# A change to a kernel

A Trainium2 kernel in Tile for eight cores. Each change is traced through the code before it is run; then its result is given, and at the end why.

## The inputs

From the reference program:

~~~python
D_MODEL = 1024
BATCH = 1
SEQ = 256
DEPTH = 1
CHUNK = 64
N_MEM = 256
A_HEADS = 8
A_HEAD_DIM = 64
KV_RANK = 128
IDX_HEADS = 8
IDX_DIM = 32
TOPK_MAX = 256
Q_BLOCK = 128
CONV_CH = 512
CONV_WIDTH = 31
C_HEADS = 4
C_HEAD_DIM = 128
N_BRANCH = 3
N_EXPERTS = 32
TOP_K = 4
D_EXPERT = 1024
SWIGLU_LIMIT = 7.0
SWIGLU_ALPHA = 1.702
MOE_BLOCK = 256
LN_EPS = 1e-5
NEG_INF = -1e30
A_SCALE = A_HEAD_DIM ** -0.5
IDX_SCALE = (IDX_HEADS * IDX_DIM) ** -0.5
C_SCALE = C_HEAD_DIM ** -0.5
DN_ALPHA = (2 * DEPTH) ** 0.25
DN_BETA = (8 * DEPTH) ** -0.25
SPLITS = (A_HEADS * A_HEAD_DIM, KV_RANK, IDX_HEADS * IDX_DIM, IDX_DIM, IDX_HEADS,
          2 * CONV_CH, C_HEADS * C_HEAD_DIM, N_BRANCH * D_MODEL)
D_IN = sum(SPLITS)
kernel_name = 'hybrid_dsa_conformer_memory_moe_deepnorm'
_first_inputs = setup_float32
~~~

The reference program's inputs, by name, type and shape, before any split over the cores:

~~~text
x: bfloat16 [1, 256, 1024]
mem: bfloat16 [1, 256, 1024]
ln0_g: bfloat16 [1024]
ln0_b: bfloat16 [1024]
w_in: bfloat16 [1, 1024, 5544]
b_in: bfloat16 [1, 5544]
kv_norm_g: bfloat16 [1, 128]
w_uk: bfloat16 [1, 8, 128, 64]
w_uv: bfloat16 [1, 8, 128, 64]
w_o_a: bfloat16 [1, 512, 1024]
w_dw: bfloat16 [1, 31, 512]
b_dw: bfloat16 [1, 512]
conv_ln_g: bfloat16 [1, 512]
conv_ln_b: bfloat16 [1, 512]
w_pw2: bfloat16 [1, 512, 1024]
b_pw2: bfloat16 [1, 1024]
w_mem_k: bfloat16 [1, 1024, 512]
w_mem_v: bfloat16 [1, 1024, 512]
w_o_c: bfloat16 [1, 512, 1024]
w_out: bfloat16 [1, 1024, 1024]
b_out: bfloat16 [1, 1024]
ln1_g: bfloat16 [1, 1024]
ln1_b: bfloat16 [1, 1024]
w_router: bfloat16 [1, 1024, 32]
b_router: bfloat16 [1, 32]
w1: bfloat16 [1, 32, 1024, 2048]
b1: bfloat16 [1, 32, 2048]
w2: bfloat16 [1, 32, 1024, 1024]
b2: bfloat16 [1, 32, 1024]
ln2_g: bfloat16 [1, 1024]
ln2_b: bfloat16 [1, 1024]
~~~

## The kernel

This version passes the check below.

~~~python
import numpy as np
import ml_dtypes
import concourse.bass as bass
from concourse import mybir
C8 = ("core_a", "core_b", "hbm")
BF = mybir.dt.bfloat16
F32 = mybir.dt.float32
ALU = mybir.AluOpType
ACTF = mybir.ActivationFunctionType
AX = mybir.AxisListType
RG = [list(range(8))]
NB = 2.0 ** 0.25
EPS = 1e-5
A_SCALE = 64 ** -0.5
C_SCALE = 128 ** -0.5
BIG = 1e30
NE, NL = 4, 4
DEPTH = 1 << 20
O_QA, O_CKV, O_QI, O_KI, O_WI, O_GLU, O_QC, O_GATE = 0, 512, 640, 896, 928, 936, 1960, 2472
def input_shard_spec():
    return {
        "x": (None, C8, None),
        "w_uk": (None, C8, None, None),
        "w_o_a": (None, None, C8),
        "w_pw2": (None, None, C8),
        "b_pw2": (None, C8),
        "w_dw": (None, None, C8),
        "b_dw": (None, C8),
        "w_mem_k": (None, None, C8),
        "w_mem_v": (None, None, C8),
        "w_o_c": (None, None, C8),
        "w_out": (None, C8, None),
        "w1": (None, C8, None, None),
        "b1": (None, C8, None),
        "w2": (None, C8, None, None),
        "b2": (None, C8, None),
    }
def _const_bf16():
    p = np.arange(128)
    ident = np.eye(128)
    sel = (p[:, None] % 32 == p[None, :] % 32) * 1.0
    lt = (p[:, None] < p[None, :]) * 1.0
    s64 = (p[:, None] % 64 == np.arange(64)[None, :]) * 1.0
    rq = np.zeros((128, 2, 32))
    for a in range(2):
        rq[p, a, 16 * a + p % 16] = 1.0
    hm = (p[:, None] // 32 == np.arange(4)[None, :]) * 1.0
    t = np.concatenate([ident, sel, lt, s64, rq.reshape(128, 64), hm], axis=1)
    return t.astype(ml_dtypes.bfloat16)
def _core_f32():
    p = np.arange(128)
    m = p % 32
    t = np.zeros((8, 128, 4), np.float32)
    for c in range(8):
        q = 32 * c + m
        t[c, :, 0] = -q
        t[c, :, 1] = 64 * (q // 64) + 63
        for g in range(2):
            h = 4 * g + p // 32
            t[c, :, 2 + g] = -(2.0 ** -(h + 1.0))
    return t
class _InOrder:
    def __init__(self, tc, eng):
        self._tc, self._eng, self.held = tc, eng, True
    def __getattr__(self, name):
        f = getattr(self._eng, name)
        if not callable(f):
            return f
        def call(*a, **k):
            r = f(*a, **k)
            if self.held and hasattr(r, "ins"):
                self._tc.keep_in_program_order(r)
            return r
        return call
def kernel(tc, ins, outs):
    nc = tc.nc
    V, S, T = (_InOrder(tc, e) for e in (nc.vector, nc.scalar, nc.tensor))
    G, SY = nc.gpsimd, nc.sync
    out = outs[0]
    pid = SY.partition_id()
    pidv = nc.vector.partition_id()
    P_ = tc.sbuf_pool(name="pers", bufs=1)
    P = P_.__enter__()
    WE_ = tc.sbuf_pool(name="wearly", bufs=NE)
    WE = WE_.__enter__()
    F_ = tc.sbuf_pool(name="front", bufs=1)
    F = F_.__enter__()
    PS_ = tc.psum_pool(name="psf", bufs=8)
    PS = PS_.__enter__()
    def ps(p=128, n=512, dt=F32):
        return PS.tile([p, n], dt, name="ps")
    ctab = nc.inline_tensor(_const_bf16(), name="ctab")
    qtab = nc.inline_tensor(_core_f32(), name="qtab")
    b_in = ins["b_in"]
    wv = ins["w_in"][0].rearrange("(k p) n -> p k n", p=128)
    sent = []
    def ld(out_, in_, kb):
        d = SY.dma_start(out=out_, in_=in_)
        tc.keep_in_program_order(d)
        sent.append((d, kb * 1024))
        tot, j = 0, len(sent) - 1
        while j >= 0 and tot + sent[j][1] <= DEPTH:
            tot += sent[j][1]
            j -= 1
        if j >= 0:
            tc.add_manual_dep(d.ins, sent[j][0].ins.name,
                              mybir.DependencyInfo(mybir.DependencyClass.Sync, mybir.DependencyReason.DATA),
                              reason="loads in flight")
        return d
    xo = F.tile([128, 256], BF, name="xo")
    ld(xo[:], ins["x"][0].rearrange("m (g f) -> g m f", g=4), 64)
    ct = P.tile([128, 516], BF, name="ct")
    S.dma_start(out=ct[:], in_=ctab[:, :])
    ident, sel, lt = (ct[:, 128 * i:128 * i + 128] for i in range(3))
    s64 = ct[:, 384:448]
    rq = ct[:, 448:512].rearrange("p (a m) -> p a m", a=2)
    hm = ct[:, 512:516]
    tvb = P.tile([128, 7, 256], BF, name="tvb")
    def ldb(i, v):
        ld(tvb[:, i], v.rearrange("(g f) -> g f", g=4).unsqueeze(1).broadcast_to([4, 32, 256]), 64)
    ldb(0, ins["ln0_g"])
    ldb(1, ins["ln0_b"])
    wik = F.tile([128, 8, 424], BF, name="wik")
    for j in range(2):
        ld(wik[:, 4 * j:4 * j + 4], wv[:, 4 * j:4 * j + 4, O_CKV:O_CKV + 424], 424)
    bik = F.tile([1, 424], BF, name="bik")
    ld(bik[:], b_in[:, O_CKV:O_CKV + 424], 1)
    gvb = F.tile([32, 128], BF, name="gvb")
    ld(gvb[:], ins["kv_norm_g"][0].unsqueeze(0).broadcast_to([32, 128]), 8)
    qt = P.tile([128, 4], F32, name="qt")
    ld(qt[:], qtab[bass.ds(pid, 1), :, :].rearrange("o p c -> p (o c)"), 2)
    mem = F.tile([128, 2, 1024], BF, name="mem", tag="mem_s")
    ld(mem[:], ins["mem"][0].rearrange("(a p) d -> p a d", p=128), 512)
    wmk = F.tile([128, 8, 64], BF, name="wmk")
    ld(wmk[:], ins["w_mem_k"][0].rearrange("(k p) n -> p k n", p=128), 256)
    wmv = F.tile([128, 8, 64], BF, name="wmv")
    ld(wmv[:], ins["w_mem_v"][0].rearrange("(k p) n -> p k n", p=128), 256)
    wqa = F.tile([128, 8, 64], BF, name="wqa")
    ld(wqa[:], wv[:, :, bass.ds(pid * 64 + O_QA, 64)], 256)
    wqc = F.tile([128, 8, 64], BF, name="wqc")
    ld(wqc[:], wv[:, :, bass.ds(pid * 64 + O_QC, 64)], 256)
    wuk = F.tile([128, 64], BF, name="wuk")
    ld(wuk[:], ins["w_uk"][0, 0], 32)
    vr = F.tile([32, 128], BF, name="vr")
    nc.vector.memset(vr[:], 0.0)
    ld(vr[0:1, 0:64], b_in[:, bass.ds(pid * 64 + O_QA, 64)], 1)
    ld(vr[1:4, 0:64], b_in[0, O_GLU:O_GLU + 1536].rearrange("(r n) -> r n", r=3)[:, bass.ds(pid * 64, 64)], 1)
    wgg = F.tile([128, 8, 64], BF, name="wgg")
    ld(wgg[:], wv[:, :, bass.ds(pid * 64 + O_GLU + 512, 64)], 256)
    wga = F.tile([128, 8, 64], BF, name="wga")
    ld(wga[:], wv[:, :, bass.ds(pid * 64 + O_GLU, 64)], 256)
    wdr = F.tile([16, 128], BF, name="wdr")
    nc.vector.memset(wdr[:], 0.0)
    ld(wdr[0:15], ins["w_dw"][0, 0:30].rearrange("(i d) f -> i d f", d=2), 4)
    ld(wdr[15:16, 0:64], ins["w_dw"][0, 30:31], 1)
    ld(vr[4:5, 0:64], ins["b_dw"][:, :], 1)
    ld(vr[5:13, 0:64], ins["conv_ln_g"][0].rearrange("(k p) -> k p", p=64), 1)
    ld(vr[13:21, 0:64], ins["conv_ln_b"][0].rearrange("(k p) -> k p", p=64), 1)
    ld(vr[21:22, :], ins["b_pw2"][:, :], 1)
    ld(vr[22:25, :], b_in[0, O_GATE:].rearrange("(i n) -> i n", i=3)[:, bass.ds(pid * 128, 128)], 1)
    wgt = F.tile([128, 8, 3, 128], BF, name="wgt")
    for i in range(3):
        ld(wgt[:, :, i], wv[:, :, bass.ds(pid * 128 + O_GATE + 1024 * i, 128)], 512)
    wuv = F.tile([128, 8, 64], BF, name="wuv")
    ld(wuv[:], ins["w_uv"][0].rearrange("h r d -> r h d"), 256)
    wpb = F.tile([64, 8, 128], BF, name="wpw")
    ld(wpb[:], ins["w_pw2"][0].rearrange("(k p) n -> p k n", p=64), 256)
    wob, wcb = (F.tile([128, 4, 128], BF, name=n) for n in ("woa", "woc"))
    for t_, n in ((wcb, "w_o_c"), (wob, "w_o_a")):
        ld(t_[:], ins[n][0].rearrange("(k p) n -> p k n", p=128), 256)
    ldb(2, ins["b_out"][0])
    ldb(3, ins["ln1_g"][0])
    ldb(4, ins["ln1_b"][0])
    wout = F.tile([128, 1024], BF, name="wout")
    ld(wout[:], ins["w_out"][0], 256)
    wrt = F.tile([128, 8, 32], BF, name="wrt")
    ld(wrt[:], ins["w_router"][0].rearrange("(k p) n -> p k n", p=128), 128)
    brr = F.tile([1, 32], BF, name="brr")
    ld(brr[:], ins["b_router"][:, :], 1)
    b1r = P.tile([16, 4, 128], BF, name="b1r")
    ld(b1r[:], ins["b1"][0].rearrange("e (j f) -> j e f", j=16), 16)
    b2r = P.tile([4, 1024], BF, name="b2r")
    ld(b2r[:], ins["b2"][0], 8)
    ldb(5, ins["ln2_g"][0])
    ldb(6, ins["ln2_b"][0])
    w1v = [ins["w1"][0, e].rearrange("(k p) (t n) -> p k t n", p=128, t=2) for e in range(4)]
    w2v = [ins["w2"][0, e].rearrange("(k p) n -> p k n", p=128) for e in range(4)]
    def load_unit(pool, e, u):
        if u < 2:
            t = pool.tile([128, 8, 2, 512], BF, name="wu")
            for j in range(4):
                for h_ in range(2):
                    ld(t[:, 2 * j:2 * j + 2, h_], w1v[e][:, 2 * j:2 * j + 2, h_, 512 * u:512 * u + 512], 256)
        else:
            t = pool.tile([128, 8, 1024], BF, name="wu")
            for j in range(8):
                ld(t[:, j], w2v[e][:, j], 256)
        return t
    units = {}
    for i in range(NE):
        units[divmod(i, 3)] = load_unit(WE, *divmod(i, 3))
    hT = F.tile([128, 8, 256], BF, name="hT")
    kA = F.tile([128, 256], F32, name="kA")
    ckT = F.tile([128, 256], BF, name="ckT")
    qlr = F.tile([128, 8, 32], BF, name="qlr")
    qcr = F.tile([64, 8, 32], BF, name="qcr")
    kTr = F.tile([64, 8, 256], BF, name="kTr")
    vr_ = F.tile([128, 2, 8, 64], BF, name="vr_")
    cvr = F.tile([64, 8, 32], BF, name="cvr")
    cuA = F.tile([64, 8, 8, 2, 16], BF, name="cuA")
    ocA = F.tile([128, 8, 4, 2, 16], BF, name="ocA")
    oaA = F.tile([128, 8, 4, 2, 16], BF, name="oaA")
    orec = F.tile([128, 2, 1024], BF, name="orec")
    h1A = P.tile([128, 2, 1024], BF, name="h1A")
    gA = P.tile([128, 2, 32], F32, name="gA")
    rec = P.tile([128, 2, 1024], BF, name="rec")
    bufs_ = [t[:] for t in (hT, kA, ckT, qlr, qcr, kTr, vr_, cvr, cuA, ocA, oaA, orec, h1A, gA)]
    cm_ = tc.collective(replica_groups=RG, shared_outs=bufs_, sems=12)
    cc = cm_.__enter__()
    nx = [0]
    def exchange(items, form="repeat"):
        s_ = cc.sems[nx[0]]
        nx[0] += 1
        inc = 0
        for dst, src, pattern, kw in items:
            inc += cc.remote_dma_broadcast_einops(dst, src, remote_sem=s_, **{form: pattern}, **kw)
        cc.wait_inc(s_, inc, acquire=[i[0] for i in items])
    mh = P.tile([128, 1], F32, name="mh")
    nc.vector.memset(mh[:], -0.5)
    onesb = P.tile([128, 128], BF, name="onesb")
    nc.vector.memset(onesb[:], 1.0)
    ones32 = P.tile([128, 128], F32, name="ones32")
    nc.vector.memset(ones32[:], 1.0)
    epsr = P.tile([1, 4], F32, name="epsr")
    nc.vector.memset(epsr[:], 0.0)
    nc.vector.memset(epsr[:, 1:2], EPS)
    z1 = F.tile([1, 128], BF, name="z1")
    nc.vector.memset(z1[:], 1.0)
    up = F.tile([128, 288], BF, name="up")
    nc.vector.memset(up[:], 0.0)
    iof = P.tile([128, 256], F32, name="iof")
    G.iota(iof[:], pattern=[[1, 256]], base=0, channel_multiplier=0, allow_small_or_imprecise_dtypes=True)
    selm = P.tile([128, 2, 128], F32, name="selm")
    V.tensor_scalar(out=selm[:, 0], in0=sel, scalar1=1.0 / 1024, scalar2=None, op0=ALU.mult)
    V.tensor_scalar(out=selm[:, 1], in0=sel, scalar1=-1.0 / 1024, scalar2=None, op0=ALU.mult)
    sel32 = F.tile([128, 128], F32, name="sel32")
    S.copy(sel32[:], sel)
    def ln_mid(src, ss, gi, u, pool, nm):
        pm = pool()
        T.matmul(pm[:, 0:3], lhsT=ones32[0:1], rhs=epsr[:, 0:3], start=True, stop=False, skip_group_check=True)
        V.tensor_tensor(out=u[:], in0=src[:], in1=tvb[:, gi], op=ALU.mult)
        T.matmul(pm[:, 0:2], lhsT=selm[:, 0], rhs=ss[:], start=False, stop=True, skip_group_check=True)
        T.matmul(pm[:, 2:3], lhsT=selm[:, 1], rhs=ss[:, 0:1], start=False, stop=True, skip_group_check=True)
        mm = P.tile([128, 3], F32, name=nm + "mm")
        V.tensor_copy(mm[:], pm[:, 0:3])
        r = P.tile([128, 1], F32, name=nm + "r")
        V.scalar_tensor_tensor(out=r[:], in0=mm[:, 0:1], scalar=mm[:, 2:3], in1=mm[:, 1:2], op0=ALU.mult, op1=ALU.add)
        G.tensor_tensor(out=r[:], in0=r[:], in1=mh[:], op=ALU.pow)
        V.scalar_tensor_tensor(out=u[:], in0=tvb[:, gi], scalar=mm[:, 2:3], in1=u[:], op0=ALU.mult, op1=ALU.add)
        return r
    h0 = F.tile([128, 256], F32, name="h0")
    t0_ = F.tile([128, 256], F32, name="t0_")
    sq = F.tile([128, 256], F32, name="sq")
    s0 = F.tile([128, 2], F32, name="s0")
    V.tensor_reduce(out=s0[:, 0:1], in_=xo[:], axis=AX.X, op=ALU.add)
    S.activation(out=sq[:], in_=xo[:], func=ACTF.Square, accum_out=s0[:, 1:2])
    r0 = ln_mid(xo, s0, 0, t0_, ps, "l0")
    wkr = F.tile([128, 8, 4, 32], BF, name="wkr")
    V.tensor_copy(wkr[:], wik[:, :, 384:416].unsqueeze(2).broadcast_to([128, 8, 4, 32]))
    bkr = F.tile([1, 4, 32], BF, name="bkr")
    V.tensor_copy(bkr[:], bik[:, 384:416].unsqueeze(1).broadcast_to([1, 4, 32]))
    hi = F.tile([128, 2, 256], BF, name="hi")
    V.scalar_tensor_tensor(out=hi[:, 0], in0=t0_[:], scalar=r0[:], in1=tvb[:, 1], op0=ALU.mult, op1=ALU.add)
    pt = ps(128, 512, BF)
    for b in range(2):
        T.transpose(pt[:, 128 * b:128 * b + 128], hi[:, 0, 128 * b:128 * b + 128], ident)
    V.scalar_tensor_tensor(out=h0[:], in0=t0_[:], scalar=r0[:], in1=tvb[:, 1], op0=ALU.mult, op1=ALU.add)
    hO = F.tile([128, 2, 8, 32], BF, name="hO")
    S.copy(hO[:, 0].rearrange("p k m -> p (k m)"), pt[:, 0:256])
    kb = [2 * (j % 4) + j // 4 for j in range(8)]
    exchange([(hT[:, 4 * i:4 * i + 4].rearrange("p k (r m) -> p k r m", r=8), hO[:, 0, 4 * i:4 * i + 4], "R p k m -> S p k R m", {})
              for i in range(2)])
    V.tensor_tensor(out=hi[:, 1], in0=h0[:], in1=hi[:, 0], op=ALU.subtract)
    pt2 = ps(128, 512, BF)
    for b in range(2):
        T.transpose(pt2[:, 128 * b:128 * b + 128], hi[:, 1, 128 * b:128 * b + 128], ident)
    S.copy(hO[:, 1].rearrange("p k m -> p (k m)"), pt2[:, 0:256])
    pk = ps()
    T.matmul(pk[:, 0:32], lhsT=bkr[:].rearrange("p r d -> p (r d)"), rhs=z1[:, 0:32], start=True, stop=False)
    for l in range(2):
        for j in range(8):
            T.matmul(pk[:, 0:32], lhsT=wkr[:, kb[j]].rearrange("p r d -> p (r d)"), rhs=hO[:, l, j],
                     start=False, stop=(l == 1 and j == 7))
    kO = F.tile([128, 32], F32, name="kO")
    V.tensor_copy(kO[:], pk[:, 0:32])
    exchange([(kA[:].rearrange("p (r m) -> p r m", r=8), kO[:], "R p m -> S p R m", {})])
    pcO = ps()
    T.matmul(pcO[0:32, 0:128], lhsT=z1[0:1, 0:32], rhs=bik[:, 0:128], start=True, stop=False)
    for j in range(8):
        T.matmul(pcO[0:32, 0:128], lhsT=hO[:, 0, j], rhs=wik[:, kb[j], 0:128], start=False, stop=(j == 7))
    css = F.tile([32, 2], F32, name="css")
    csq = F.tile([32, 128], F32, name="csq")
    S.activation(out=csq[:], in_=pcO[0:32, 0:128], func=ACTF.Square, accum_out=css[:, 0:1])
    qbd = F.tile([128, 2, 4, 32], F32, name="qbd")
    for g in range(2):
        pq = ps()
        T.matmul(pq[:, 0:32], lhsT=bik[:, 128 + 128 * g:256 + 128 * g], rhs=z1[:, 0:32], start=True, stop=False)
        for l in range(2):
            for j in range(8):
                T.matmul(pq[:, 0:32], lhsT=wik[:, kb[j], 128 + 128 * g:256 + 128 * g], rhs=hO[:, l, j],
                         start=False, stop=(l == 1 and j == 7))
        V.tensor_tensor(out=qbd[:, g], in0=pq[:, 0:32].unsqueeze(1).broadcast_to([128, 4, 32]),
                        in1=hm.unsqueeze(2).broadcast_to([128, 4, 32]), op=ALU.mult)
        if g == 0:
            V.tensor_scalar(out=css[:, 1:2], in0=css[:, 0:1], scalar1=1.0 / 128, scalar2=EPS, op0=ALU.mult, op1=ALU.add)
            G.tensor_tensor(out=css[:, 1:2], in0=css[:, 1:2], in1=mh[0:32], op=ALU.pow)
    pwx = ps()
    T.matmul(pwx[0:32, 0:8], lhsT=z1[:, 0:32], rhs=bik[:, 416:424], start=True, stop=False)
    for l in range(2):
        for j in range(8):
            T.matmul(pwx[0:32, 0:8], lhsT=hO[:, l, j], rhs=wik[:, kb[j], 416:424], start=False, stop=(l == 1 and j == 7))
    w32 = F.tile([32, 8], F32, name="w32")
    V.tensor_copy(w32[:], pwx[0:32, 0:8])
    pwr = ps()
    T.matmul(pwr[:, 0:8], lhsT=sel32[0:32], rhs=w32[:], start=True, stop=True)
    cO = F.tile([32, 128], BF, name="cO")
    V.scalar_tensor_tensor(out=cO[:], in0=pcO[0:32, 0:128], scalar=css[:, 1:2], in1=gvb[:], op0=ALU.mult, op1=ALU.mult)
    wx = F.tile([128, 2, 4], F32, name="wx")
    V.tensor_tensor(out=wx[:], in0=pwr[:, 0:8].rearrange("p (g h) -> p g h", g=2), in1=hm.unsqueeze(1).broadcast_to([128, 2, 4]), op=ALU.mult)
    wcol = F.tile([128, 2], F32, name="wcol")
    V.tensor_reduce(out=wcol[:], in_=wx[:], axis=AX.X, op=ALU.add)
    pcT = ps(128, 32, BF)
    T.transpose(pcT[:, 0:32], cO[:], ident[0:32, 0:32])
    cOT = F.tile([128, 32], BF, name="cOT")
    S.copy(cOT[:], pcT[:, 0:32])
    exchange([(ckT[:].rearrange("p (r m) -> p r m", r=8), cOT[:], "R p m -> S p R m", {})])
    adm = F.tile([128, 256], F32, name="adm", tag="adm_s")
    V.tensor_scalar(out=adm[:], in0=iof[:], scalar1=qt[:, 1:2], scalar2=-BIG, op0=ALU.is_gt, op1=ALU.mult)
    memT = F.tile([128, 8, 256], BF, name="memT", tag="memT_s")
    for k2 in range(2):
        pm_ = ps(128, 1024, BF)
        for k in range(4):
            for a in range(2):
                T.transpose(pm_[:, 256 * k + 128 * a:256 * k + 128 * a + 128], mem[:, a, 512 * k2 + 128 * k:512 * k2 + 128 * k + 128], ident)
        S.copy(memT[:, 4 * k2:4 * k2 + 4].rearrange("p k n -> p (k n)"), pm_[:])
    pmk = ps()
    for k in range(8):
        T.matmul(pmk[0:64, 0:256], lhsT=wmk[:, k], rhs=memT[:, k], start=(k == 0), stop=(k == 7))
    pmv = ps()
    for a in range(2):
        for k in range(8):
            T.matmul(pmv[:, 64 * a:64 * a + 64], lhsT=memT[:, k, 128 * a:128 * a + 128], rhs=wmv[:, k], start=(k == 0), stop=(k == 7))
    kvs = F.tile([64, 256], BF, name="kvs")
    S.activation(out=kvs[:], in_=pmk[0:64, 0:256], func=ACTF.Identity, scale=C_SCALE)
    vvs = F.tile([128, 2, 64], BF, name="vvs")
    S.copy(vvs[:].rearrange("p a d -> p (a d)"), pmv[:, 0:128])
    pu = ps(64, 128, BF)
    T.transpose(pu[0:64, 0:128], wuk[:], ident)
    wukT = F.tile([64, 128], BF, name="wukT")
    S.copy(wukT[:], pu[0:64, 0:128])
    exchange([(kTr[:], kvs[:], "R p f -> S p R f", {}),
              (vr_[:], vvs[:], "R p a d -> S p a R d", {})])
    rel = F.tile([128, 2, 256], F32, name="rel")
    psc = ps()
    for g in range(2):
        pg = ps()
        T.matmul(pg[:, 0:256], lhsT=qbd[:, g].rearrange("p h m -> p (h m)"), rhs=kA[:], start=True, stop=True)
        V.tensor_scalar(out=rel[:, g], in0=pg[:, 0:256], scalar1=0.0, scalar2=wcol[:, g:g + 1], op0=ALU.max, op1=ALU.mult)
    pv = ps(128, 64, BF)
    T.transpose(pv[:, 0:32], vr[:], ident[0:32, 0:32])
    T.transpose(pv[:, 32:48], wdr[:], ident[0:16, 0:16])
    vc = F.tile([128, 48], F32, name="vc")
    S.copy(vc[:], pv[:, 0:48])
    vch = F.tile([128, 4], F32, name="vch")
    S.activation(out=vch[:, 0:3], in_=vc[:, 22:25], func=ACTF.Copy, scale=0.5)
    S.activation(out=vch[:, 3:4], in_=vc[:, 2:3], func=ACTF.Copy, scale=0.5)
    for g in range(2):
        T.matmul(psc[:, 0:256], lhsT=sel32[:], rhs=rel[:, g], start=(g == 0), stop=(g == 1))
    sc = F.tile([128, 256], F32, name="sc", tag="sc_s")
    V.tensor_tensor(out=sc[:], in0=psc[:, 0:256], in1=adm[:], op=ALU.add)
    wk1 = F.tile([128, 256], F32, name="wk1", tag="wk1_s")
    cur = [sc]
    def top8():
        m8 = F.tile([128, 8], F32, name="m8", bufs=2)
        V.max(out=m8[:], in_=cur[0][:])
        V.match_replace(out=wk1[:], in_to_replace=m8[:], in_values=cur[0][:], imm_value=-3.0e38)
        cur[0] = wk1
    top8()
    pa = ps()
    for j in range(8):
        T.matmul(pa[0:64, 0:256], lhsT=wqa[:, kb[j]], rhs=hT[:, j], start=(j == 0), stop=(j == 7))
    qa = F.tile([64, 256], BF, name="qa")
    S.activation(out=qa[:], in_=pa[0:64, 0:256], func=ACTF.Identity, bias=vc[0:64, 0:1], scale=1.0)
    pc = ps()
    for j in range(8):
        T.matmul(pc[0:64, 0:256], lhsT=wqc[:, kb[j]], rhs=hT[:, j], start=(j == 0), stop=(j == 7))
    pl = ps()
    T.matmul(pl[:, 0:256], lhsT=wukT[:], rhs=qa[:], start=True, stop=True)
    qcs = F.tile([64, 256], BF, name="qcs")
    S.activation(out=qcs[:], in_=pc[0:64, 0:256], func=ACTF.Identity, bias=vc[0:64, 3:4], scale=1.0)
    qls = F.tile([128, 256], BF, name="qls")
    S.activation(out=qls[:], in_=pl[:, 0:256], func=ACTF.Identity, scale=A_SCALE)
    exchange([(qcr[:], qcs[:], "R p (S m) -> S p R m", {}), (qlr[:], qls[:], "R p (S m) -> S p R m", {})], "rearrange")
    top8()
    wdg = F.tile([128, 16, 64], BF, name="wdg")
    G.tensor_tensor(out=wdg[:], in0=s64.unsqueeze(1).broadcast_to([128, 16, 64]),
                    in1=vc[:, 32:48].unsqueeze(2).broadcast_to([128, 16, 64]), op=ALU.mult)
    pga, pgg = ps(), ps()
    for pg_, w_ in ((pgg, wgg), (pga, wga)):
        for j in range(8):
            T.matmul(pg_[0:64, 0:256], lhsT=w_[:, kb[j]], rhs=hT[:, j], start=(j == 0), stop=(j == 7))
    gt = F.tile([64, 256], F32, name="gt")
    S.activation(out=gt[:], in_=pgg[0:64, 0:256], func=ACTF.Tanh, bias=vch[0:64, 3:4], scale=0.5)
    ga = F.tile([64, 256], F32, name="ga")
    S.activation(out=ga[:], in_=pga[0:64, 0:256], func=ACTF.Identity, bias=vc[0:64, 1:2], scale=1.0)
    V.scalar_tensor_tensor(out=up[0:64, 30:286], in0=gt[:], scalar=1.0, in1=ga[:], op0=ALU.add, op1=ALU.mult)
    V.scalar_tensor_tensor(out=up[64:128, 29:285], in0=gt[:], scalar=1.0, in1=ga[:], op0=ALU.add, op1=ALU.mult)
    top8()
    pcv = ps()
    for i in range(16):
        T.matmul(pcv[0:64, 0:256], lhsT=wdg[:, i], rhs=up[:, 2 * i:2 * i + 256], start=(i == 0), stop=(i == 15))
    cvs = F.tile([64, 256], BF, name="cvs")
    S.activation(out=cvs[:], in_=pcv[0:64, 0:256], func=ACTF.Identity, bias=vc[0:64, 4:5], scale=0.5)
    exchange([(cvr[:], cvs[:], "R p (S m) -> S p R m", {})], "rearrange")
    top8()
    pcl = ps()
    for h in range(4):
        for b in range(2):
            T.matmul(pcl[32 * h:32 * h + 32, 0:256], lhsT=qcr[:, 2 * h + b], rhs=kTr[:, 2 * h + b],
                     start=(b == 0), stop=(b == 1))
    cm = F.tile([128, 4], F32, name="cm")
    V.tensor_reduce(out=cm[:, 0:1], in_=pcl[:, 0:256], axis=AX.X, op=ALU.max, negate=True)
    pCf = F.tile([128, 256], F32, name="pCf")
    S.activation(out=pCf[:], in_=pcl[:, 0:256], func=ACTF.Exp, bias=cm[:, 0:1], scale=1.0, accum_out=cm[:, 2:3])
    pcn = ps(128, 256, BF)
    for b in range(2):
        T.transpose(pcn[:, 128 * b:128 * b + 128], ckT[:, 128 * b:128 * b + 128], ident)
    ckN = F.tile([128, 2, 128], BF, name="ckN")
    S.copy(ckN[:].rearrange("p b n -> p (b n)"), pcn[:])
    dist = F.tile([128, 256], F32, name="dist")
    S.activation(out=dist[:], in_=iof[:], func=ACTF.Abs, bias=qt[:, 0:1], scale=1.0)
    sd = F.tile([128, 2, 256], BF, name="sd")
    for g in range(2):
        S.activation(out=sd[:, g], in_=dist[:], func=ACTF.Identity, scale=qt[:, 2 + g:3 + g])
    top8()
    V.reciprocal(cm[:, 3:4], cm[:, 2:3])
    pC = F.tile([128, 256], BF, name="pC")
    V.tensor_scalar(out=pC[:], in0=pCf[:], scalar1=cm[:, 3:4], scalar2=None, op0=ALU.mult)
    pct = ps(128, 256, BF)
    for b in range(2):
        T.transpose(pct[:, 128 * b:128 * b + 128], pC[:, 128 * b:128 * b + 128], ident)
    pCT = F.tile([128, 2, 128], BF, name="pCT")
    S.copy(pCT[:].rearrange("p b n -> p (b n)"), pct[:, 0:256])
    pco = ps()
    for h in range(4):
        for b in range(2):
            T.matmul(pco[:, 32 * h:32 * h + 32], lhsT=vr_[:, b, 2 * h:2 * h + 2, :].rearrange("p r d -> p (r d)"),
                     rhs=pCT[:, b, 32 * h:32 * h + 32], start=(b == 0), stop=(b == 1))
    ocT = F.tile([128, 4, 32], BF, name="ocT")
    S.copy(ocT[:].rearrange("p b m -> p (b m)"), pco[:, 0:128])
    exchange([(ocA[:].rearrange("p r b a q -> p r (b a q)"), ocT[:].rearrange("p b m -> p (b m)"), "R p f -> S p R f", {})])
    top8()
    cvf = cvr[:]
    cq = F.tile([64, 8, 32], F32, name="cq")
    S.activation(out=cq[:], in_=cvf, func=ACTF.Square)
    pst = ps()
    for R in range(8):
        T.matmul(pst[0:32, 0:1], lhsT=cvf[:, R], rhs=onesb[0:64, 0:1], start=(R == 0), stop=(R == 7))
    for R in range(8):
        T.matmul(pst[0:32, 1:2], lhsT=cq[:, R], rhs=ones32[0:64, 0:1], start=(R == 0), stop=(R == 7))
    cst = F.tile([32, 4], F32, name="cst")
    V.tensor_scalar(out=cst[:, 0:2], in0=pst[0:32, 0:2], scalar1=1.0 / 512, scalar2=None, op0=ALU.mult)
    V.scalar_tensor_tensor(out=cst[:, 2:3], in0=cst[:, 0:1], scalar=cst[:, 0:1], in1=cst[:, 1:2], op0=ALU.mult, op1=ALU.subtract)
    V.tensor_scalar(out=cst[:, 2:3], in0=cst[:, 2:3], scalar1=-1.0, scalar2=EPS, op0=ALU.mult, op1=ALU.add)
    cst2 = F.tile([32, 1], F32, name="cst2")
    G.tensor_tensor(out=cst2[:], in0=cst[:, 2:3], in1=mh[0:32], op=ALU.pow)
    dg = F.tile([32, 64], F32, name="dg")
    S.activation(out=dg[:, 0:32], in_=ident[0:32, 0:32], func=ACTF.Identity, scale=cst[:, 0:1])
    S.activation(out=dg[:, 32:64], in_=ident[0:32, 0:32], func=ACTF.Identity, scale=cst2[:])
    pbc = ps()
    T.matmul(pbc[0:64, 0:64], lhsT=ones32[0:32, 0:64], rhs=dg[:], start=True, stop=True)
    cbc = F.tile([64, 64], F32, name="cbc")
    S.copy(cbc[:], pbc[0:64, 0:64])
    cn = F.tile([64, 8, 32], F32, name="cn")
    b8 = lambda ap: ap.unsqueeze(1).broadcast_to([64, 8, 32])
    b32 = lambda ap: ap.unsqueeze(2).broadcast_to([64, 8, 32])
    G.tensor_tensor(out=cn[:], in0=cvf, in1=b8(cbc[:, 0:32]), op=ALU.subtract)
    G.tensor_tensor(out=cn[:], in0=cn[:], in1=b8(cbc[:, 32:64]), op=ALU.mult)
    G.tensor_tensor(out=cn[:], in0=cn[:], in1=b32(vc[0:64, 5:13]), op=ALU.mult)
    G.tensor_tensor(out=cn[:], in0=cn[:], in1=b32(vc[0:64, 13:21]), op=ALU.add)
    ctt = F.tile([64, 8, 32], F32, name="ctt")
    S.activation(out=ctt[:], in_=cn[:], func=ACTF.Tanh, scale=0.5)
    o3 = lambda p_: p_[:, 0:256].rearrange("p (a r q) -> p a r q", a=2, r=8)
    gts = F.tile([128, 3, 256], F32, name="gts")
    for i in range(3):
        pgt = ps()
        for j in range(8):
            T.matmul(o3(pgt), lhsT=wgt[:, kb[j], i], rhs=hT[:, j].rearrange("p (r a q) -> p a r q", r=8, a=2), start=(j == 0), stop=(j == 7))
        S.activation(out=gts[:, i], in_=pgt[:, 0:256], func=ACTF.Tanh, bias=vch[:, i:i + 1], scale=0.5)
    top8()
    top8()
    wr32 = F.tile([128, 8, 32], F32, name="wr32")
    S.copy(wr32[:], wrt[:])
    br32 = F.tile([1, 32], F32, name="br32")
    S.copy(br32[:], brr[:])
    ident32 = F.tile([128, 128], F32, name="ident32")
    S.copy(ident32[:], ident)
    lgp = [ps(), ps()]
    for g in range(2):
        T.matmul(lgp[g][:, 0:256], lhsT=qlr[:, 4 * g:4 * g + 4].rearrange("p h m -> p (h m)"), rhs=ckT[:],
                 start=True, stop=False, skip_group_check=True)
        T.matmul(lgp[g][:, 0:256], lhsT=ident, rhs=sd[:, g], start=False, stop=False, skip_group_check=True)
    mb = F.tile([128, 256], BF, name="mb")
    V.tensor_scalar(out=mb[:], in0=wk1[:], scalar1=-2.0e38, scalar2=-BIG, op0=ALU.is_gt, op1=ALU.mult)
    cu = F.tile([64, 8, 32], BF, name="cu")
    V.scalar_tensor_tensor(out=cu[:], in0=ctt[:], scalar=1.0, in1=cn[:], op0=ALU.add, op1=ALU.mult)
    exchange([(cuA[:].rearrange("p r b a q -> p r (b a q)"), cu[:].rearrange("p b m -> p (b m)"), "R p f -> S p R f", {})])
    for g in range(2):
        T.matmul(lgp[g][:, 0:256], lhsT=ident, rhs=mb[:], start=False, stop=True, skip_group_check=True)
    l0 = F.tile([128, 2, 256], F32, name="l0")
    pA = F.tile([128, 2, 256], BF, name="pA")
    sm = F.tile([128, 6], F32, name="sm")
    for g in range(2):
        V.tensor_reduce(out=sm[:, g:g + 1], in_=lgp[g][:, 0:256], axis=AX.X, op=ALU.max, negate=True)
        S.activation(out=l0[:, g], in_=lgp[g][:, 0:256], func=ACTF.Exp, bias=sm[:, g:g + 1], scale=1.0, accum_out=sm[:, 2 + g:3 + g])
    pT = ps(128, 512, BF)
    for g in range(2):
        V.reciprocal(sm[:, 4 + g:5 + g], sm[:, 2 + g:3 + g])
        V.tensor_scalar(out=pA[:, g], in0=l0[:, g], scalar1=sm[:, 4 + g:5 + g], scalar2=None, op0=ALU.mult)
        for b in range(2):
            T.transpose(pT[:, 256 * b + 128 * g:256 * b + 128 * g + 128], pA[:, g, 128 * b:128 * b + 128], ident)
    pTs = F.tile([128, 2, 256], BF, name="pTs")
    S.copy(pTs[:, 0], pT[:, 0:256])
    V.tensor_copy(pTs[:, 1], pT[:, 256:512])
    po = ps()
    for b in range(2):
        T.matmul(po[:, 0:256], lhsT=ckN[:, b], rhs=pTs[:, b], start=(b == 0), stop=(b == 1))
    olT = F.tile([128, 8, 32], BF, name="olT")
    V.tensor_copy(olT[:].rearrange("p h m -> p (h m)"), po[:, 0:256])
    pe0, pe1 = ps(), ps()
    for h in range(8):
        o_ = 64 * (h % 2)
        T.matmul((pe0, pe1)[h % 2][o_:o_ + 64, 32 * (h // 2):32 * (h // 2) + 32], lhsT=wuv[:, h], rhs=olT[:, h], start=True, stop=True)
    oaT = F.tile([128, 4, 32], BF, name="oaT")
    V.tensor_copy(oaT[0:64].rearrange("p b m -> p (b m)"), pe0[0:64, 0:128])
    S.copy(oaT[64:128].rearrange("p b m -> p (b m)"), pe1[64:128, 0:128])
    exchange([(oaA[:].rearrange("p r b a q -> p r (b a q)"), oaT[:].rearrange("p b m -> p (b m)"), "R p f -> S p R f", {})])
    nat = lambda t, b: t[:, :, b].rearrange("p r a q -> p a r q")
    pyb, pyc, pya = ps(), ps(), ps()
    for b in range(4):
        T.matmul(o3(pyc), lhsT=wcb[:, b], rhs=nat(ocA, b), start=(b == 0), stop=(b == 3))
    for b in range(8):
        T.matmul(o3(pyb), lhsT=wpb[:, b], rhs=nat(cuA, b), start=(b == 0), stop=(b == 7))
    yb = F.tile([128, 256], F32, name="yb")
    S.activation(out=yb[:], in_=pyb[:, 0:256], func=ACTF.Identity, bias=vc[:, 21:22], scale=0.5)
    mx = F.tile([128, 256], F32, name="mx", tag="adm_s")
    my = F.tile([128, 256], F32, name="my", tag="sc_s")
    V.scalar_tensor_tensor(out=my[:], in0=gts[:, 2], scalar=1.0, in1=pyc[:, 0:256], op0=ALU.add, op1=ALU.mult)
    V.scalar_tensor_tensor(out=mx[:], in0=gts[:, 1], scalar=1.0, in1=yb[:], op0=ALU.add, op1=ALU.mult)
    V.tensor_tensor(out=mx[:], in0=mx[:], in1=my[:], op=ALU.add)
    V.scalar_tensor_tensor(out=t0_[:], in0=h0[:], scalar=NB, in1=tvb[:, 2], op0=ALU.mult, op1=ALU.add)
    for b in range(4):
        T.matmul(o3(pya), lhsT=wob[:, b], rhs=nat(oaA, b), start=(b == 0), stop=(b == 3))
    mz = F.tile([128, 256], F32, name="mz", tag="wk1_s")
    V.scalar_tensor_tensor(out=mz[:], in0=gts[:, 0], scalar=1.0, in1=pya[:, 0:256], op0=ALU.add, op1=ALU.mult)
    mxb = F.tile([128, 256], BF, name="mxb")
    V.tensor_tensor(out=mxb[:], in0=mz[:], in1=mx[:], op=ALU.add)
    opar = F.tile([128, 2, 1024], BF, name="opar", tag="mem_s")
    for a in range(2):
        for n in range(2):
            pw = ps()
            T.matmul(pw[:], lhsT=mxb[:, 128 * a:128 * a + 128], rhs=wout[:, 512 * n:512 * n + 512], start=True, stop=True)
            if n:
                V.tensor_scalar(out=opar[:, a, 512 * n:512 * n + 512], in0=pw[:], scalar1=0.5, scalar2=None, op0=ALU.mult)
            else:
                S.activation(out=opar[:, a, 512 * n:512 * n + 512], in_=pw[:], func=ACTF.Identity, scale=0.5)
    exchange([(orec[:], opar[:], "R (S q) a f -> S (R q) a f", {})], "rearrange")
    def sum8(dst, rec_):
        for a in range(2):
            for g in range(4):
                T.matmul(dst[32 * g:32 * g + 32, 0:256], lhsT=rq[:, a], rhs=rec_[:, a, 256 * g:256 * g + 256], start=(a == 0), stop=(a == 1))
    pso = ps()
    sum8(pso, orec)
    pre1 = F.tile([128, 256], F32, name="pre1")
    s1 = F.tile([128, 2], F32, name="s1")
    V.scalar_tensor_tensor(out=pre1[:], in0=pso[:, 0:256], scalar=1.0, in1=t0_[:], op0=ALU.mult, op1=ALU.add, accum_out=s1[:, 0:1])
    S.activation(out=sq[:], in_=pre1[:], func=ACTF.Square, accum_out=s1[:, 1:2])
    u1 = F.tile([128, 256], F32, name="u1")
    r1 = ln_mid(pre1, s1, 3, u1, ps, "l1")
    h1 = P.tile([128, 256], F32, name="h1")
    h1b = P.tile([128, 256], BF, name="h1b")
    V.scalar_tensor_tensor(out=h1[:], in0=u1[:], scalar=r1[:], in1=tvb[:, 4], op0=ALU.mult, op1=ALU.add)
    S.copy(h1b[:], h1[:])
    exchange([(h1A[:, :, 256 * g:256 * g + 256], h1b[32 * g:32 * g + 32], "R (a q) f -> S (R q) a f", dict(sizes={"a": 2}))
              for g in range(4)])
    pht = ps()
    for b in range(2):
        T.transpose(pht[:, 128 * b:128 * b + 128], h1[:, 128 * b:128 * b + 128], ident32[:])
    h1T = F.tile([128, 2, 4, 32], F32, name="h1T")
    V.tensor_copy(h1T[:].rearrange("p b g m -> p (b g m)"), pht[:, 0:256])
    plg = ps()
    T.matmul(plg[0:32, 0:32], lhsT=ones32[0:1, 0:32], rhs=br32[:], start=True, stop=False)
    for k in range(8):
        g, b = divmod(k, 2)
        T.matmul(plg[0:32, 0:32], lhsT=h1T[:, b, g], rhs=wr32[:, k], start=False, stop=(k == 7))
    lgt = F.tile([32, 32], F32, name="lgt")
    V.tensor_copy(lgt[:], plg[0:32, 0:32])
    t8 = F.tile([32, 8], F32, name="t8")
    V.max(out=t8[:], in_=lgt[:])
    r2 = F.tile([32, 4], F32, name="r2")
    V.tensor_scalar(out=r2[:, 0:1], in0=t8[:, 0:1], scalar1=-1.0, scalar2=None, op0=ALU.mult)
    ex = F.tile([32, 32], F32, name="ex")
    S.activation(out=ex[:], in_=lgt[:], func=ACTF.Exp, bias=r2[:, 0:1], scale=1.0)
    gm = F.tile([32, 32], F32, name="gm")
    V.scalar_tensor_tensor(out=gm[:], in0=lgt[:], scalar=t8[:, 3:4], in1=ex[:], op0=ALU.is_ge, op1=ALU.mult, accum_out=r2[:, 1:2])
    V.reciprocal(r2[:, 2:3], r2[:, 1:2])
    gg = F.tile([32, 32], F32, name="gg")
    V.tensor_scalar(out=gg[:], in0=gm[:], scalar1=r2[:, 2:3], scalar2=None, op0=ALU.mult)
    exchange([(gA[:], gg[:], "R (a q) f -> S (R q) a f", dict(sizes={"a": 2}))])
    cm_.__exit__(None, None, None)
    e16 = P.tile([16, 16, 64], BF, name="e16")
    S.copy(e16[:], ct[0:16, 0:16].unsqueeze(2).broadcast_to([16, 16, 64]))
    go = P.tile([128, 2, 4], F32, name="go")
    V.tensor_copy(go[:], gA[:, :, bass.ds(pidv * 4, 4)])
    mo = P.tile([128, 2, 4], BF, name="mo")
    V.tensor_scalar(out=mo[:], in0=go[:], scalar1=0.0, scalar2=None, op0=ALU.is_gt)
    gob = P.tile([128, 2, 4], BF, name="gob")
    S.copy(gob[:], go[:])
    pp = ps()
    T.matmul(pp[:, 0:4], lhsT=lt, rhs=mo[:, 0], start=True, stop=True)
    T.matmul(pp[:, 4:8], lhsT=lt, rhs=mo[:, 1], start=True, stop=False)
    T.matmul(pp[:, 4:8], lhsT=onesb[:], rhs=mo[:, 0], start=False, stop=True)
    pos = P.tile([128, 2, 4], F32, name="pos")
    V.tensor_scalar(out=pos[:], in0=mo[:], scalar1=-1000.0, scalar2=1000.0, op0=ALU.mult, op1=ALU.add)
    V.tensor_tensor(out=pos[:].rearrange("p a e -> p (a e)"), in0=pos[:].rearrange("p a e -> p (a e)"), in1=pp[:, 0:8], op=ALU.add)
    pcnt = ps()
    for a in range(2):
        T.matmul(pcnt[0:1, 0:4], lhsT=onesb[:, 0:1], rhs=mo[:, a], start=(a == 0), stop=(a == 1))
    pgt_ = ps(128, 256, BF)
    for a in range(2):
        T.transpose(pgt_[0:4, 128 * a:128 * a + 128], gob[:, a], ident)
    goT = P.tile([4, 2, 128], BF, name="goT")
    S.copy(goT[:].rearrange("p a t -> p (a t)"), pgt_[0:4, 0:256])
    cnt = P.tile([1, 3, 4], mybir.dt.int32, name="cnt")
    V.tensor_copy(cnt[:, 0], pcnt[0:1, 0:4])
    for i in range(2):
        V.tensor_scalar(out=cnt[:, 1 + i], in0=pcnt[0:1, 0:4], scalar1=64.0 + 64 * i, scalar2=None, op0=ALU.is_gt)
    PS_.__exit__(None, None, None)
    F_.__exit__(None, None, None)
    V.held = S.held = T.held = False
    WL_ = tc.sbuf_pool(name="wlate", bufs=NL, reuse_waits="tile")
    WL = WL_.__enter__()
    M_ = tc.sbuf_pool(name="moe", bufs=2, reuse_waits="tile")
    M = M_.__enter__()
    PM_ = tc.psum_pool(name="psm", bufs=1, reuse_waits="tile")
    PM = PM_.__enter__()
    for i in range(NE, 12):
        units[divmod(i, 3)] = load_unit(WL if i < NE + NL else WE, *divmod(i, 3))
    def psm():
        return PM.tile([128, 512], F32, name="hp", bufs=4)
    acc = [[PM.tile([128, 512], F32, name=f"acc{a}{n}") for n in range(2)] for a in range(2)]
    for a in range(2):
        for n in range(2):
            T.matmul(acc[a][n][:], lhsT=goT[:, a], rhs=b2r[:, 512 * n:512 * n + 512], start=True, stop=False, skip_group_check=True)
    def gather(e, s0_):
        SS = M.tile([128, 2, 64], BF, name="SS")
        SG = M.tile([128, 2, 2, 64], BF, name="SG")
        for a in range(2):
            V.tensor_scalar(out=SS[:, a], in0=iof[:, s0_:s0_ + 64], scalar1=pos[:, a, e:e + 1], scalar2=None, op0=ALU.is_equal)
        px = psm()
        for k in range(8):
            for a in range(2):
                T.matmul(px[:, 64 * k:64 * k + 64], lhsT=h1A[:, a, 128 * k:128 * k + 128], rhs=SS[:, a], start=(a == 0), stop=(a == 1))
        xg = M.tile([128, 8, 64], BF, name="xg")
        S.copy(xg[:].rearrange("p k c -> p (k c)"), px[:])
        for a in range(2):
            for d in range(2):
                V.tensor_scalar(out=SG[:, a, d], in0=iof[:, s0_:s0_ + 64], scalar1=pos[:, a, e:e + 1], scalar2=go[:, a, e:e + 1],
                                op0=ALU.is_equal, op1=ALU.mult)
        sgp = PM.tile([128, 256], BF, name="hp", bufs=4)
        for a in range(2):
            T.transpose(sgp[:, 128 * a:128 * a + 128], SG[:, a].rearrange("p d c -> p (d c)"), ident)
        sgT = M.tile([128, 256], BF, name="sgT")
        V.tensor_scalar(out=sgT[:], in0=sgp[:], scalar1=0.5, scalar2=None, op0=ALU.mult)
        return xg, sgT
    def up_half(e, u, xg, act):
        w = units[(e, u)]
        pgu = psm()
        for t_ in range(2):
            T.matmul(pgu[:, 256 * t_:256 * t_ + 256], lhsT=b1r[:, e], rhs=e16[:, 8 * t_ + 4 * u:8 * t_ + 4 * u + 4].rearrange("p j c -> p (j c)"),
                     start=(t_ == 0), stop=False, skip_group_check=True)
        for t_ in range(2):
            for f in range(4):
                o_ = pgu[:, 256 * t_ + 64 * f:256 * t_ + 64 * f + 64]
                for k in range(8):
                    T.matmul(o_, lhsT=w[:, k, t_, 128 * f:128 * f + 128], rhs=xg[:, k], start=False, stop=(k == 7), skip_group_check=True)
        g7 = M.tile([128, 256], F32, name="g7")
        V.tensor_scalar(out=g7[:], in0=pgu[:, 0:256], scalar1=7.0, scalar2=None, op0=ALU.min)
        th = M.tile([128, 256], F32, name="th")
        S.activation(out=th[:], in_=g7[:], func=ACTF.Tanh, scale=0.851)
        u7 = M.tile([128, 256], F32, name="u7")
        V.tensor_scalar(out=u7[:], in0=pgu[:, 256:512], scalar1=7.0, scalar2=-7.0, op0=ALU.min, op1=ALU.max)
        V.scalar_tensor_tensor(out=g7[:], in0=th[:], scalar=1.0, in1=g7[:], op0=ALU.add, op1=ALU.mult)
        V.scalar_tensor_tensor(out=act[:, 4 * u:4 * u + 4].rearrange("p f c -> p (f c)"), in0=u7[:], scalar=1.0, in1=g7[:],
                               op0=ALU.add, op1=ALU.mult)
    def down(e, act, sgT):
        w = units[(e, 2)]
        Y = M.tile([128, 1024], BF, name="Y")
        for n in range(2):
            py = psm()
            for f in range(0, 8, 2):
                for d in range(2):
                    T.matmul(py[64 * d:64 * d + 64], lhsT=act[:, f + d], rhs=w[:, f + d, 512 * n:512 * n + 512], start=(f == 0), stop=(f == 6))
            (V.tensor_copy if n else S.copy)(Y[:, 512 * n:512 * n + 512], py[:])
            for a in range(2):
                T.matmul(acc[a][n][:], lhsT=sgT[:, 128 * a:128 * a + 128], rhs=Y[:, 512 * n:512 * n + 512], start=False,
                         stop=False, skip_group_check=True)
    def chunk(e, s0_):
        xg, sgT = gather(e, s0_)
        act = M.tile([128, 8, 64], BF, name="act")
        up_half(e, 0, xg, act)
        up_half(e, 1, xg, act)
        down(e, act, sgT)
    ET = mybir.EngineType
    EN = [ET.PE, ET.Activation, ET.DVE]
    for e in range(4):
        more = [nc.values_load(cnt[0:1, 1 + i, e:e + 1], engines=EN, min_val=0, max_val=1) for i in range(2)]
        for i in range(2):
            tc.mark_branch_hint_location(f"more{e}{i}", more[i], EN)
        chunk(e, 0)
        with tc.If(more[0] > 0, label=f"more{e}0"):
            chunk(e, 64)
        with tc.If(more[1] > 0, label=f"more{e}1"):
            chunk(e, 128)
            chunk(e, 192)
    zz = M.tile([1, 128], BF, name="zz", bufs=1)
    V.memset(zz[:], 0.0)
    for a in range(2):
        for n in range(2):
            T.matmul(acc[a][n][:], lhsT=zz[:], rhs=b2r[0:1, 512 * n:512 * n + 512], start=False, stop=True, skip_group_check=True)
    part = M.tile([128, 2, 1024], BF, name="part", tag="pr", bufs=2)
    for a in range(2):
        for n in range(2):
            (V.tensor_copy if n else S.copy)(part[:, a, 512 * n:512 * n + 512], acc[a][n][:])
    with tc.collective(replica_groups=RG, shared_outs=[rec[:]], sems=1) as c2_:
        c2_.wait_inc(c2_.sems[0], c2_.remote_dma_broadcast_einops(rec[:], part[:], remote_sem=c2_.sems[0],
                                                                  rearrange="R (S q) a f -> S (R q) a f"), acquire=[rec[:]])
    pf = psm()
    sum8(pf, rec)
    pre2 = M.tile([128, 256], F32, name="pre2", bufs=1)
    s2 = M.tile([128, 2], F32, name="s2", bufs=1)
    sq2 = M.tile([128, 256], F32, name="sq2", bufs=1)
    u2 = M.tile([128, 256], F32, name="u2", bufs=1)
    V.scalar_tensor_tensor(out=pre2[:], in0=h1[:], scalar=NB, in1=pf[:, 0:256], op0=ALU.mult, op1=ALU.add, accum_out=s2[:, 0:1])
    S.activation(out=sq2[:], in_=pre2[:], func=ACTF.Square, accum_out=s2[:, 1:2])
    rr2 = ln_mid(pre2, s2, 5, u2, psm, "l2")
    fo = M.tile([128, 256], BF, name="fo", bufs=1)
    V.scalar_tensor_tensor(out=fo[:], in0=u2[:], scalar=rr2[:], in1=tvb[:, 6], op0=ALU.mult, op1=ALU.add)
    fA = P.tile([128, 2, 1024], BF, name="fA")
    with tc.collective(replica_groups=RG, shared_outs=[fA[:]], sems=1) as c3_:
        inc = 0
        for g in range(4):
            inc += c3_.remote_dma_broadcast_einops(fA[:, :, 256 * g:256 * g + 256], fo[32 * g:32 * g + 32], remote_sem=c3_.sems[0],
                                                   repeat="R (a q) f -> S (R q) a f", sizes={"a": 2})
        c3_.wait_inc(c3_.sems[0], inc, acquire=[fA[:]])
    ov = out[0].rearrange("(r a q) f -> a r q f", r=8, a=2)
    for a in range(2):
        (SY, S)[a].dma_start(out=ov[a], in_=fA[:, a])
    for p_ in (PM_, M_, WL_, WE_, P_):
        p_.__exit__(None, None, None)
~~~

## The check

Each version is built for the chip and then run in the instruction-level simulator with its race detector on. The run must end, and the outputs must be finite and agree with the reference within bounds. A version can fail by a data race, a semaphore race, a deadlock, NaN or inf, wrong values, a read of memory that it has not written, or a refusal by the build. The simulator fills memory that was never written with NaN and refuses most reads of bytes that still belong to an earlier tile. Tile gives a tile its slot at its first write; tiles of one tag take their slots in the order in which the code first writes them, while other ready work may be reordered; a deadlock over slots is found when the kernel is built.

## Change 1, to the kernel above

~~~diff
--- before.py
+++ after.py
@@ -662,25 +662,28 @@
     for a in range(2):
         for n in range(2):
             T.matmul(acc[a][n][:], lhsT=goT[:, a], rhs=b2r[:, 512 * n:512 * n + 512], start=True, stop=False, skip_group_check=True)
+    cond = [False]
+    def mt(shape, dt, name, bufs):
+        c = cond[0]
+        return M.tile(shape, dt, name=name + ("c" if c else ""), bufs=1 if c else bufs)
     def gather(e, s0_):
-        SS = M.tile([128, 2, 64], BF, name="SS")
-        SG = M.tile([128, 2, 2, 64], BF, name="SG")
+        SS = mt([128, 2, 64], BF, "SS", 3)
+        SG = mt([128, 2, 2, 64], BF, "SG", 3)
         for a in range(2):
             V.tensor_scalar(out=SS[:, a], in0=iof[:, s0_:s0_ + 64], scalar1=pos[:, a, e:e + 1], scalar2=None, op0=ALU.is_equal)
         px = psm()
         for k in range(8):
             for a in range(2):
                 T.matmul(px[:, 64 * k:64 * k + 64], lhsT=h1A[:, a, 128 * k:128 * k + 128], rhs=SS[:, a], start=(a == 0), stop=(a == 1))
-        xg = M.tile([128, 8, 64], BF, name="xg")
+        xg = mt([128, 8, 64], BF, "xg", 3)
         S.copy(xg[:].rearrange("p k c -> p (k c)"), px[:])
         for a in range(2):
-            for d in range(2):
-                V.tensor_scalar(out=SG[:, a, d], in0=iof[:, s0_:s0_ + 64], scalar1=pos[:, a, e:e + 1], scalar2=go[:, a, e:e + 1],
-                                op0=ALU.is_equal, op1=ALU.mult)
+            V.tensor_scalar(out=SG[:, a], in0=iof[:, s0_:s0_ + 64].unsqueeze(1).broadcast_to([128, 2, 64]), scalar1=pos[:, a, e:e + 1],
+                            scalar2=go[:, a, e:e + 1], op0=ALU.is_equal, op1=ALU.mult)
         sgp = PM.tile([128, 256], BF, name="hp", bufs=4)
         for a in range(2):
             T.transpose(sgp[:, 128 * a:128 * a + 128], SG[:, a].rearrange("p d c -> p (d c)"), ident)
-        sgT = M.tile([128, 256], BF, name="sgT")
+        sgT = mt([128, 256], BF, "sgT", 3)
         V.tensor_scalar(out=sgT[:], in0=sgp[:], scalar1=0.5, scalar2=None, op0=ALU.mult)
         return xg, sgT
     def up_half(e, u, xg, act):
@@ -694,18 +697,18 @@
                 o_ = pgu[:, 256 * t_ + 64 * f:256 * t_ + 64 * f + 64]
                 for k in range(8):
                     T.matmul(o_, lhsT=w[:, k, t_, 128 * f:128 * f + 128], rhs=xg[:, k], start=False, stop=(k == 7), skip_group_check=True)
-        g7 = M.tile([128, 256], F32, name="g7")
+        g7 = mt([128, 256], F32, "g7", 2)
         V.tensor_scalar(out=g7[:], in0=pgu[:, 0:256], scalar1=7.0, scalar2=None, op0=ALU.min)
-        th = M.tile([128, 256], F32, name="th")
+        th = mt([128, 256], F32, "th", 2)
         S.activation(out=th[:], in_=g7[:], func=ACTF.Tanh, scale=0.851)
-        u7 = M.tile([128, 256], F32, name="u7")
+        u7 = mt([128, 256], F32, "u7", 2)
         V.tensor_scalar(out=u7[:], in0=pgu[:, 256:512], scalar1=7.0, scalar2=-7.0, op0=ALU.min, op1=ALU.max)
         V.scalar_tensor_tensor(out=g7[:], in0=th[:], scalar=1.0, in1=g7[:], op0=ALU.add, op1=ALU.mult)
         V.scalar_tensor_tensor(out=act[:, 4 * u:4 * u + 4].rearrange("p f c -> p (f c)"), in0=u7[:], scalar=1.0, in1=g7[:],
                                op0=ALU.add, op1=ALU.mult)
     def down(e, act, sgT):
         w = units[(e, 2)]
-        Y = M.tile([128, 1024], BF, name="Y")
+        Y = mt([128, 1024], BF, "Y", 2)
         for n in range(2):
             py = psm()
             for f in range(0, 8, 2):
@@ -717,28 +720,37 @@
                          stop=False, skip_group_check=True)
     def chunk(e, s0_):
         xg, sgT = gather(e, s0_)
-        act = M.tile([128, 8, 64], BF, name="act")
+        act = mt([128, 8, 64], BF, "act", 2)
         up_half(e, 0, xg, act)
         up_half(e, 1, xg, act)
         down(e, act, sgT)
     ET = mybir.EngineType
     EN = [ET.PE, ET.Activation, ET.DVE]
+    more = [[nc.values_load(cnt[0:1, 1 + i, e:e + 1], engines=EN, min_val=0, max_val=1) for i in range(2)] for e in range(4)]
+    nxt = gather(0, 0)
     for e in range(4):
-        more = [nc.values_load(cnt[0:1, 1 + i, e:e + 1], engines=EN, min_val=0, max_val=1) for i in range(2)]
-        for i in range(2):
-            tc.mark_branch_hint_location(f"more{e}{i}", more[i], EN)
-        chunk(e, 0)
-        with tc.If(more[0] > 0, label=f"more{e}0"):
+        tc.mark_branch_hint_location(f"more{e}0", more[e][0], EN)
+        xg, sgT = nxt
+        act = M.tile([128, 8, 64], BF, name="act")
+        up_half(e, 0, xg, act)
+        up_half(e, 1, xg, act)
+        if e < 3:
+            nxt = gather(e + 1, 0)
+        down(e, act, sgT)
+        with tc.If(more[e][0] > 0, label=f"more{e}0"):
+            tc.mark_branch_hint_location(f"more{e}1", more[e][1], EN)
+            cond[0] = True
             chunk(e, 64)
-        with tc.If(more[1] > 0, label=f"more{e}1"):
-            chunk(e, 128)
-            chunk(e, 192)
+            with tc.If(more[e][1] > 0, label=f"more{e}1"):
+                chunk(e, 128)
+                chunk(e, 192)
+        cond[0] = False
     zz = M.tile([1, 128], BF, name="zz", bufs=1)
     V.memset(zz[:], 0.0)
     for a in range(2):
         for n in range(2):
             T.matmul(acc[a][n][:], lhsT=zz[:], rhs=b2r[0:1, 512 * n:512 * n + 512], start=False, stop=True, skip_group_check=True)
-    part = M.tile([128, 2, 1024], BF, name="part", tag="pr", bufs=2)
+    part = M.tile([128, 2, 1024], BF, name="part", bufs=1)
     for a in range(2):
         for n in range(2):
             (V.tensor_copy if n else S.copy)(part[:, a, 512 * n:512 * n + 512], acc[a][n][:])
~~~

### Trace

1. The hunks, in order.
   - `cond` and `mt`: a helper that gives tags "SS", "SG" and so on outside the conditionals, and "SSc", "SGc" and so on with `bufs=1` inside.
   - `gather`: SS, SG, xg, sgT go from 2 slots to 3. The two writes of `SG[:, a, d]` become one write of `SG[:, a]` from a broadcast input.
   - `up_half`: g7, th, u7 go through `mt` with 2 slots.
   - `down`: Y goes through `mt` with 2 slots.
   - `chunk`: act goes through `mt`.
   - Main loop: all eight `values_load` calls move ahead of it, `gather(e + 1, 0)` comes before `down(e, ...)`, and the second `tc.If` is nested in the first.
   - `part`: one slot under its own name.

2. Does `mt` name the tags consistently? `cond[0]` is False for `gather(0, 0)` and for each unconditional stage. It becomes True inside the first If, before `chunk(e, 64)`, and False after that If at loop level. A Python `with` body is always traced, so the flag is True for all three conditional chunks and False for the next expert. The unconditional act is `M.tile(..., name="act")` with the pool default of 2; the conditional one is "actc" with 1. No tag gets two values of bufs.

3. Space in M, bytes per partition. SS 256, SG 512, xg 1024, sgT 512 make 2304; three slots make 6912. g7, th, u7 at 1024 each, twice, make 6144. Y at 2048 twice is 4096, and act at 1024 twice is 2048. That is 19200. The conditional set is 8448. `part` is 4096. The single tiles (pre2, sq2, u2 at 1024, fo 512, zz 256, s2 small) are about 3.9 KB. M is about 35.7 KB. WE and WL hold eight units of 16384, or 131072. P holds about 27.5 KB (tvb 3584, h1A, rec, fA 4096 each, b2r and e16 2048 each, and smaller tiles). The total is about 194 KB in thousands of bytes, against roughly 208 KiB, or 212992, that the Trainium skill's SBUF page gives as usable. About 18 KB is left, so space closes.

4. Is the new SG instruction legal and equal? `out=SG[:, a]` is [128, 2, 64]. `in0` is `iof[:, s0_:s0_ + 64].unsqueeze(1).broadcast_to([128, 2, 64])`, a step of 0 over d on the free side of a source. `pos` and `go` are F32 [128, 1] scalars. Every byte of `SG[:, a]` is written for a = 0 and 1, before `T.transpose` reads `SG[:, a]`. Both d copies get the same value as the old loop gave. Dim 0 remains the partition, so the partition rule is kept.

5. Slots of the pipelined tiles. SS, xg, SG, sgT for expert 0 take slot 0, expert 1 slot 1, expert 2 slot 2, expert 3 slot 0 again.
   - First trip, e=0: `gather(1, 0)` writes slot 1 while `down(0)` still needs sgT slot 0. They are distinct.
   - Middle trip, e=2: `gather(3, 0)` needs slot 0, whose readers were in `gather(0, 0)`, `up_half(0, ...)` and `down(0, ...)`, all earlier in code. That wait is satisfiable.
   - Last trip, e=3: `if e < 3` skips the gather, and `nxt` is the pair made at e=2.
   `xg, sgT = nxt` is taken before `nxt` is rebound, so `down(e, act, sgT)` uses its own sgT.

6. Can the single conditional slots deadlock? In `chunk(e, 64)`, `up_half(e, 0)` writes g7c, thc, u7c; their last reader is the VectorE write into act. `up_half(e, 1)` first writes g7c after that, and nothing in u=0 needs a u=1 tile. actc is allocated once per chunk and is released after `down`. For chunk(128) then chunk(192), xgc waits on the matmuls of up_half(128, 1), and sgTc and Yc wait on the acc matmuls of down(128). Each awaited reader is earlier in code and depends only on earlier tiles. Every wait points backwards.

7. PSUM: "hp" has 4 banks and the acc tiles take the other 4. The order per expert is now pgu, pgu, px, sgp, py, py. Take e=0 after the first gather: px b0, sgp b1, pgu b2, pgu b3, px(1) b0, sgp(1) b1, py b2, py b3. px(1) needs the S.copy of px(0), already required by the up halves. py in b2 needs the g7 and u7 reads of the first pgu. No hp tile is held across the If: px(1) and sgp(1) end in xg and sgT. Could a bank conflict arise? Each live tile has its own bank and Tile orders reuse, so no.

8. Tiles crossing the conditional: xg and sgT of expert e+1 are written before `tc.If(more[e][0] > 0)` and read after it. No conditional code writes those tags, since it uses the c-suffixed ones. Hence the data is intact whether the branch is taken or skipped. Tile draws the waits from the accesses, as for `pos`, `go` and acc, which also live across.

9. Does nesting change what is computed? `cnt[:, 1]` is count > 64, `cnt[:, 2]` is count > 128. The second implies the first, so chunks 128 and 192 run for exactly the same experts. For a count of 100: chunks 0 and 64. For 200: all four. acc receives the same products.

10. Early register loads: `cnt` is fully written (`cnt[:, 0]`, then `cnt[:, 1 + i]`) before the M pool opens and never again, so loading all eight values early reads the same numbers. Eight values stay live on each of three engines instead of a pair per expert; the Trainium skill does not say how many registers there are, and eight is modest. The inner hint sits before `chunk(e, 64)` and its value already exists. All three engines in EN evaluate both conditions, and the bodies issue only on TensorE, ScalarE and VectorE.

11. Weight reuse: units 8 to 11 reuse WE slots of units 0 to 3. Unit 8 waits for the readers of (0, 0), the last of which are in expert 0's nested If. No reader of unit 0 needs unit 8, and the early gather touches only h1A and tables. Expert 2's down, which reads unit 8, comes after that release. No cycle is added. `part` is written once, and its old second slot had no user.

12. Weighing: slots, banks, bytes, shapes and branch conditions all close. The riskiest new access is xg and sgT read after the If that separates them from their writers; the separate tags from `name + ("c" if c else "")` close it. What remains is register pressure and the build of nested conditionals, with no line showing a fault. The forecast is a pass.

Verdict before the run: it passes the check (chance of passing: 82 in 100).

### Result

The version passed the check.

## Why change 1 passed

A near version deadlocked:

~~~text
concourse.bass_interp.DeadlockException: Deadlock detected!
Tile xg_1345 (needed by I-1320, BassTileConditionalBlock from kernel.py::736) is waiting for a slot of tag 'xg' (without tag= or offset=, a tile's tag is its name) of pool 'moe' (bufs=3); only 1 of that tag's slots is held (by xg_1286), but this control-flow block can't start until as many are free as its body uses.
Tile wu_941 (needed by I-942, InstDMACopy from kernel.py::98) is waiting for a slot of tag 'wu' (without tag= or offset=, a tile's tag is its name) of pool 'wearly' (bufs=4); all of that tag's slots are held by wu_182, wu_191, wu_200, wu_209.
[cut]
~~~

From that version to this one (the hunks that bear on the fault; 4 others are left out):

~~~diff
--- before.py
+++ after.py
@@ -663,7 +663,11 @@
         for n in range(2):
             T.matmul(acc[a][n][:], lhsT=goT[:, a], rhs=b2r[:, 512 * n:512 * n + 512], start=True, stop=False, skip_group_check=True)
+    cond = [False]
+    def mt(shape, dt, name, bufs):
+        c = cond[0]
+        return M.tile(shape, dt, name=name + ("c" if c else ""), bufs=1 if c else bufs)
     def gather(e, s0_):
-        SS = M.tile([128, 2, 64], BF, name="SS", bufs=3)
-        SG = M.tile([128, 2, 2, 64], BF, name="SG", bufs=3)
+        SS = mt([128, 2, 64], BF, "SS", 3)
+        SG = mt([128, 2, 2, 64], BF, "SG", 3)
         for a in range(2):
             V.tensor_scalar(out=SS[:, a], in0=iof[:, s0_:s0_ + 64], scalar1=pos[:, a, e:e + 1], scalar2=None, op0=ALU.is_equal)
@@ -672,5 +676,5 @@
             for a in range(2):
                 T.matmul(px[:, 64 * k:64 * k + 64], lhsT=h1A[:, a, 128 * k:128 * k + 128], rhs=SS[:, a], start=(a == 0), stop=(a == 1))
-        xg = M.tile([128, 8, 64], BF, name="xg", bufs=3)
+        xg = mt([128, 8, 64], BF, "xg", 3)
         S.copy(xg[:].rearrange("p k c -> p (k c)"), px[:])
         for a in range(2):
@@ -680,5 +684,5 @@
         for a in range(2):
             T.transpose(sgp[:, 128 * a:128 * a + 128], SG[:, a].rearrange("p d c -> p (d c)"), ident)
-        sgT = M.tile([128, 256], BF, name="sgT", bufs=3)
+        sgT = mt([128, 256], BF, "sgT", 3)
         V.tensor_scalar(out=sgT[:], in0=sgp[:], scalar1=0.5, scalar2=None, op0=ALU.mult)
         return xg, sgT
@@ -736,8 +740,10 @@
         with tc.If(more[e][0] > 0, label=f"more{e}0"):
             tc.mark_branch_hint_location(f"more{e}1", more[e][1], EN)
+            cond[0] = True
             chunk(e, 64)
             with tc.If(more[e][1] > 0, label=f"more{e}1"):
                 chunk(e, 128)
                 chunk(e, 192)
+        cond[0] = False
     zz = M.tile([1, 128], BF, name="zz", bufs=1)
     V.memset(zz[:], 0.0)
~~~

The weakest place is the pair made by `nxt = gather(e + 1, 0)`: its `xg` and `sgT` stay live across `with tc.If(more[e][0] > 0, ...)`, since their readers, the next expert's `up_half` and `down`, follow that block.

The deciding rule comes from the message: a control-flow block "can't start until as many are free as its body uses". In the near version the outer If's body holds `chunk(e, 64)`, `chunk(e, 128)` and `chunk(e, 192)`, three gathers that each take a slot of the tag `xg` with `bufs=3`. All three slots had to be free, but `xg_1286` held one; by the code that is the prefetched tile, since it alone of the `xg` tiles made before the block has readers after it. So the block could not start. The stuck `wu_941`, with all four `wearly` slots held, is likely a consequence: those weights are released by readers in or behind the block.

In this version `name + ("c" if c else "")` with `cond[0] = True` sends the body to `xgc` and `sgTc`, one slot each. No tile of those tags is live when an If begins. The shared `hp` tag is also safe, because no `hp` tile lives across an If.

The kernel before change 1 gathered inside `chunk`, so no gather tile was live when an If began.

On a chip. No chip run of this version is shown, and a pass in the simulator leaves that open.

The trace in hindsight. The forecast was right. Step 8 decided it: it names the tiles that cross the If and the separate tags, but credits them with keeping "the data is intact" and never with leaving slots free for the block to start. Step 6 looked for a deadlock only among waits inside the conditional chunks, so the whole-block demand was missed. Step 7's "No hp tile is held across the If" is the fact needed for `hp`, used there for bank order.

Step 6 is false where it says of g7c, thc and u7c that "their last reader is the VectorE write into act": thc is last read by the earlier VectorE write of g7.

Recounted, M's 19200, 8448 and 4096 bytes are right. The result settles the doubt over registers and nested conditionals for the build.

To carry over. When a prefetch makes a tile live across a Tile `If`, count the slots that the whole block's body newly takes of that tag, nested arms included, and check that so many are free while the prefetched tile is held.
